# A change to a kernel

A Trainium2 kernel in Tile for eight cores. Each change is traced through the code before it is run; then its result is given, and at the end why.

## The inputs

From the reference program:

~~~python
D_MODEL = 2048
BATCH = 1
SEQ = 256
DEPTH = 2
N_MIXERS = 2
N_GLA = (DEPTH + N_MIXERS - 1) // N_MIXERS
N_NA = DEPTH // N_MIXERS
GRID_W = 64
GLA_HEADS = 4
GLA_DK = D_MODEL // 2
GLA_DV = D_MODEL
GLA_DK_HEAD = GLA_DK // GLA_HEADS
GLA_DV_HEAD = GLA_DV // GLA_HEADS
GLA_GATE_RANK = 16
GLA_GATE_TEMP = 16.0
GLA_CHUNK = 64
NA_HEADS = 16
NA_HEAD_DIM = D_MODEL // NA_HEADS
NA_MAX_KR = 8
NA_KC = 16
NA_NCB = GRID_W // NA_KC
D_FF = 11 * D_MODEL // 4
CONV_W = 3
LN_EPS = 1e-5
RMS_EPS = 1e-6
NEG_INF = -1e9
DEEPNORM_ALPHA = (2.0 * DEPTH) ** 0.25
DEEPNORM_BETA = (8.0 * DEPTH) ** -0.25
kernel_name = "hybrid_gla_natten_convffn_deepnorm"
_drawn_inputs = setup_float32
def setup_float32(seed: int = 0) -> dict:
    key = jax.random.key(0)
    ks = jax.random.split(key, 17)
    f32 = jnp.float32
    def nrm(k, shape, s):
        return jax.random.normal(k, shape, f32) * s
    x = nrm(ks[0], (BATCH, SEQ, D_MODEL), 1.0)
    gla_cols = 2 * GLA_DK + 2 * GLA_DV + 2 * GLA_GATE_RANK
    col = jnp.arange(gla_cols)
    gla_scale = jnp.where((col >= 2 * GLA_DK) & (col < 2 * GLA_DK + GLA_DV), DEEPNORM_BETA, 1.0).astype(f32)
    gla_w_in = nrm(ks[1], (N_GLA, D_MODEL, gla_cols), D_MODEL ** -0.5) * gla_scale
    gla_w_gate_up = nrm(ks[2], (N_GLA, 2, GLA_GATE_RANK, GLA_DK), GLA_GATE_RANK ** -0.5)
    gla_b_gate = nrm(ks[3], (N_GLA, 2, GLA_DK), 0.01)
    gla_norm_g = 1.0 + nrm(ks[4], (N_GLA, GLA_DV_HEAD), 0.02)
    gla_w_out = nrm(ks[5], (N_GLA, GLA_DV, D_MODEL), GLA_DV ** -0.5 * DEEPNORM_BETA)
    na_col = jnp.arange(3 * D_MODEL)
    na_scale = jnp.where(na_col >= 2 * D_MODEL, DEEPNORM_BETA, 1.0).astype(f32)
    na_w_in = nrm(ks[6], (N_NA, D_MODEL, 3 * D_MODEL), D_MODEL ** -0.5) * na_scale
    na_rpb = nrm(ks[7], (N_NA, NA_HEADS, 2 * NA_MAX_KR - 1, 2 * NA_KC - 1), 0.05)
    na_w_out = nrm(ks[8], (N_NA, D_MODEL, D_MODEL), D_MODEL ** -0.5 * DEEPNORM_BETA)
    ffn_w_up = nrm(ks[9], (DEPTH, D_MODEL, 2 * D_FF), D_MODEL ** -0.5)
    ffn_conv_w = nrm(ks[10], (DEPTH, CONV_W, 2 * D_FF), CONV_W ** -0.5)
    ffn_conv_b = nrm(ks[11], (DEPTH, 2 * D_FF), 0.01)
    ffn_w_down = nrm(ks[12], (DEPTH, D_FF, D_MODEL), D_FF ** -0.5 * DEEPNORM_BETA)
    ln_mix_g = 1.0 + nrm(ks[13], (DEPTH, D_MODEL), 0.02)
    ln_mix_b = nrm(ks[14], (DEPTH, D_MODEL), 0.02)
    ln_ffn_g = 1.0 + nrm(ks[15], (DEPTH, D_MODEL), 0.02)
    ln_ffn_b = nrm(ks[16], (DEPTH, D_MODEL), 0.02)
    return {"x": x,
            "gla_w_in": gla_w_in, "gla_w_gate_up": gla_w_gate_up, "gla_b_gate": gla_b_gate,
            "gla_norm_g": gla_norm_g, "gla_w_out": gla_w_out,
            "na_w_in": na_w_in, "na_rpb": na_rpb, "na_w_out": na_w_out,
            "ffn_w_up": ffn_w_up, "ffn_conv_w": ffn_conv_w, "ffn_conv_b": ffn_conv_b, "ffn_w_down": ffn_w_down,
            "ln_mix_g": ln_mix_g, "ln_mix_b": ln_mix_b, "ln_ffn_g": ln_ffn_g, "ln_ffn_b": ln_ffn_b}
def setup_float32(seed=0):
    import zlib
    import numpy as np
    out = dict(_drawn_inputs(seed))
    spreads = {}
    factors = {'gla_b_gate': 8.0, 'gla_norm_g': 25.796, 'na_rpb': 34.051, 'ffn_conv_b': 8.0}
    for name, (base, spread) in spreads.items():
        noise = np.random.default_rng([zlib.crc32(name.encode()), seed]).standard_normal(out[name].shape)
        drawn = base * np.exp(spread * noise) if base else spread * noise
        out[name] = __import__('jax').numpy.asarray(drawn.astype(out[name].dtype))
    for name, factor in factors.items():
        out[name] = (out[name] * factor).astype(out[name].dtype)
    return out
def setup_inputs():
    return {k: jnp.asarray(v).astype(jnp.bfloat16) for k, v in setup_float32(0).items()}
~~~

## The kernel

This version passes the check below.

~~~python
import numpy as np
import ml_dtypes
import concourse.bass as bass
import concourse.tile as tile
from concourse import mybir
from concourse.replica_groups import get_cc_xor_peer_info
BF = mybir.dt.bfloat16
F32 = mybir.dt.float32
A = mybir.AluOpType
AF = mybir.ActivationFunctionType
X = mybir.AxisListType.X
ET = mybir.EngineType
D = 2048
DFF = 5632
ALPHA = 4.0 ** 0.25
RING_A = 18
RING_B = 2
INFLIGHT = 512
GROUP = [list(range(8))]
def input_shard_spec():
    s8 = ("core_a", "core_b", "hbm")
    return {
        "gla_w_out": (None, None, s8),
        "na_w_out": (None, None, s8),
        "ffn_w_down": (None, None, s8),
        "na_rpb": (None, s8, None, None),
    }
def _consts():
    p = np.arange(128)
    ident = np.eye(128, dtype=np.float32)
    flip = np.zeros((128, 128), np.float32)
    for a in range(128):
        flip[a, (a // 64) * 64 + 63 - a % 64] = 1.0
    mf = np.zeros((128, 128), np.float32)
    for s in range(128):
        mf[s, :] = (np.arange(128) >= s)
    mb = 1.0 - mf
    valid = np.zeros((128, 64), np.float32)
    for a in range(128):
        c = 63 - a % 64
        w0 = min(max(c - 8, 0), 48)
        valid[a, w0:w0 + 16] = 1.0
    big = (valid - 1.0) * 1e9
    bfc = np.concatenate([flip, mf, mb, valid, big], axis=1)
    return bfc.astype(ml_dtypes.bfloat16), ident
def kernel(tc, ins, outs):
    nc = tc.nc
    out = outs[0]
    pe, act, dve, pool_e, sp = nc.tensor, nc.scalar, nc.vector, nc.gpsimd, nc.sync
    pid = nc.sync.partition_id()
    bfc_np, ident_np = _consts()
    bfc_d = nc.inline_tensor(bfc_np, name="bfc")
    idf_d = nc.inline_tensor(ident_np, name="idf")
    idb_d = nc.inline_tensor(ident_np.astype(ml_dtypes.bfloat16), name="idb")
    from contextlib import ExitStack
    es = ExitStack()
    with es:
        cp = es.enter_context(tc.sbuf_pool(name="const", bufs=1))
        wpa = es.enter_context(tc.sbuf_pool(name="wringa", bufs=RING_A))
        wpb = es.enter_context(tc.sbuf_pool(name="wringb", bufs=RING_B))
        wk = es.enter_context(tc.sbuf_pool(name="work", bufs=1))
        glast = ExitStack()
        gp = glast.enter_context(tc.sbuf_pool(name="gla", bufs=1))
        pm = es.enter_context(tc.psum_pool(name="pmm", bufs=6))
        pa = es.enter_context(tc.psum_pool(name="paux", bufs=2))
        es.enter_context(tc.manual_schedule(engines={ET.PE, ET.SP, ET.Pool, ET.Activation, ET.DVE}))
        def bank(shape=(128, 258), dt=F32):
            return pm.tile(list(shape), dt, tag="mm", name="mm")
        def aux(shape, dt=F32):
            return pa.tile(list(shape), dt, tag="aux", name="aux")
        def mm(o, l, r, start, stop):
            return pe.matmul(o, l, r, start=start, stop=stop)
        loads = []
        slots = {}
        order = {}
        ring_of = []
        RINGS = {"A": RING_A, "B": RING_B}
        state = {"next": 0, "done": set(), "prefix": 0, "limit": 0, "inflight": 1536, "smalls": False}
        recent = []
        smalls = []
        gate = []
        def sync_dep(inst, on, why):
            tc.add_manual_dep(
                inst.ins, on.ins.name,
                mybir.DependencyInfo(mybir.DependencyClass.Sync, mybir.DependencyReason.DATA),
                reason=why)
        def throttled(inst, kb):
            ahead = 0
            for prev, w in reversed(recent):
                if ahead >= state["inflight"]:
                    sync_dep(inst, prev, "load order")
                    break
                ahead += w
            while gate:
                sync_dep(inst, gate.pop(), "load hold")
            recent.append((inst, kb))
        def small(n=1):
            for _ in range(n):
                if smalls:
                    o_, i_ = smalls.pop(0)
                    sp.dma_start(out=o_, in_=i_)
        def pump(upto=None):
            if upto is not None:
                state["limit"] = order[upto] + 1 if upto in order else len(loads)
            while state["next"] < min(len(loads), state["limit"]):
                nm, ring, parts = loads[state["next"]]
                used = sum(1 for j in range(state["prefix"], state["next"]) if ring_of[j] == ring)
                if used >= RINGS[ring]:
                    break
                if ring == "A":
                    t = wpa.tile([128, 2048], BF, tag="wa", name="wa")
                else:
                    t = wpb.tile([128, 8, 960], BF, tag="wb", name="wb")
                slots[nm] = t
                for dst, src in parts:
                    d_ = dst(t)
                    throttled(sp.dma_start(out=d_, in_=src), int(np.prod(d_.shape)) // 512)
                    if state["smalls"]:
                        small()
                state["next"] += 1
        def done(*names):
            for n in names:
                state["done"].add(order[n])
            while state["prefix"] in state["done"]:
                state["prefix"] += 1
            pump()
        def add_load(nm, parts, ring="A"):
            order[nm] = len(loads)
            ring_of.append(ring)
            loads.append((nm, ring, parts))
        def v8(t):
            return t[:].rearrange("q (r c) -> q r c", r=8)
        def halves(s):
            return [((lambda h: (lambda t: v8(t)[:, 4 * h:4 * h + 4, :]))(h), s[:, 4 * h:4 * h + 4, :]) for h in range(2)]
        def blk256(nm, src_rows):
            for p in range(2):
                add_load(f"{nm}{p}", halves(src_rows(p)))
        def kview(w2d, c0, n):
            return w2d[:, bass.ds(c0, n)].rearrange("(r p q) c -> q p r c", r=8, p=2, q=128)
        gw = ins["gla_w_in"][0]
        hq = pid * 128
        vq, vk = kview(gw, hq, 128), kview(gw, hq + 1024, 128)
        for p in range(2):
            add_load(f"gqk{p}", [
                ((lambda o: (lambda t: v8(t)[:, :, 128 * o:128 * o + 128]))(o), s[:, p]) for o, s in ((0, vq), (1, vk))])
        for nm, c0 in (("gv", pid * 256 + 2048), ("gg", pid * 256 + 4096)):
            v = kview(gw, c0, 256)
            blk256(nm, lambda p, v=v: v[:, p])
        vo = ins["gla_w_out"][0].rearrange("(r p q) c -> q p r c", r=8, p=2, q=128)
        blk256("go", lambda p, v=vo: v[:, p])
        def add_ffn(l):
            up = ins["ffn_w_up"][l]
            for p in range(2):
                for s, nm in ((0, "a"), (1, "b")):
                    add_load(f"u{l}{nm}{p}", halves(kview(up, pid * 704 + s * DFF, 256)[:, p]))
                parts = []
                for k in range(4):
                    for s in range(2):
                        v = kview(up, pid * 704 + s * DFF + 256, 448)[:, p]
                        parts.append(((lambda k, s: (lambda t: t[:, 2 * k:2 * k + 2, 512 * s:512 * s + 448]))(k, s), v[:, 2 * k:2 * k + 2, :]))
                add_load(f"u{l}c{p}", parts, "B")
            dn = ins["ffn_w_down"][l].rearrange("(r x) c -> r x c", r=8)
            for i in range(5):
                add_load(f"d{l}{i}", halves(dn[:, i * 128:i * 128 + 128, :].rearrange("r q c -> q r c")))
            add_load(f"d{l}5", [
                ((lambda j: (lambda t: t[:, 256 * j:256 * j + 256]))(j),
                 dn[:, 640 + 16 * j:656 + 16 * j, :]) for j in range(4)])
        bfc = cp.tile([128, bfc_np.shape[1]], BF, name="bfc")
        flipb = bfc[:, 0:128]
        mfb = bfc[:, 128:256]
        mbb = bfc[:, 256:384]
        validb = bfc[:, 384:448]
        bigb = bfc[:, 448:512]
        identt = cp.tile([128, 128], BF, name="identt")
        identb = identt[:]
        identf = cp.tile([128, 128], F32, name="identf")
        onesb = cp.tile([128, 2], BF, name="onesb")
        pexp = cp.tile([128, 2], F32, name="pexp")
        xtok = gp.tile([128, 2, 2048], BF, name="xtok")
        xot = gp.tile([128, 2, 256], BF, name="xot")
        wlr = gp.tile([128, 16, 32], BF, name="wlr")
        gup = gp.tile([32, 2, 128], BF, name="gup")
        smr = gp.tile([18, 128], BF, name="smr")
        gbr = gp.tile([2, 128], BF, name="gbr")
        cvr = gp.tile([22, 4, 128], BF, name="cvr")
        lnr = gp.tile([128, 128], BF, name="lnr")
        ngc = gp.tile([128, 2], F32, name="ngc")
        fgrow = cp.tile([128, 256], BF, name="fgrow")
        fbrow = cp.tile([128, 256], BF, name="fbrow")
        biasr = [cp.tile([128, 2, 256], BF, name=f"biasr{h}") for h in range(2)]
        dve.memset(gup[:], 0.0)
        dve.memset(onesb[:], 1.0)
        dve.memset(pexp[:], -0.5)
        warm = cp.tile([128, 2], F32, name="warm")
        def preload(f):
            act.activation(warm[:, 0:1], pexp[:, 0:1], f)
        preload(AF.Softplus)
        KH = [gp.tile([128, 1280], BF, name=f"KH{z}") for z in range(2)]
        smb = gp.tile([128, 256], F32, name="smb")
        pool_e.memset(smb[:], 1.0)
        pool_e.memset(smb[:].rearrange("p (c s) -> p c s", s=64)[:, :, 0:1], 0.0)
        for z in range(2):
            pool_e.memset(KH[z][:], 0.0)
        pidp = nc.gpsimd.partition_id()
        x2 = ins["x"][0]
        act.dma_start(out=identb, in_=idb_d[:, :])
        for hh in range(2):
            for t in range(2):
                throttled(sp.dma_start(out=xtok[:, t, 1024 * hh:1024 * hh + 1024],
                                       in_=x2[128 * t:128 * t + 128, 1024 * hh:1024 * hh + 1024]), 256)
        sp.dma_start(out=wlr[:], in_=gw[:, 6144:6176].rearrange("(k q) c -> q k c", q=128))
        pump("gqk0")
        for z in range(2):
            sp.dma_start(out=gup[16 * z:16 * z + 16, z, :], in_=ins["gla_w_gate_up"][0, z, :, bass.ds(hq, 128)])
        sp.dma_start(out=gbr[:], in_=ins["gla_b_gate"][0, :, bass.ds(hq, 128)])
        pump("gqk1")
        state["inflight"] = INFLIGHT
        state["smalls"] = True
        smalls.append((bfc[:], bfc_d[:, :]))
        smalls.append((identf[:], idf_d[:, :]))
        psm = [(smr[16:18, :], ins["gla_norm_g"][0:1, bass.ds((pidp % 2) * 256, 256)].rearrange("l (d q) -> (l d) q", q=128))]
        for i, nm in enumerate(("ln_mix_g", "ln_mix_b", "ln_ffn_g", "ln_ffn_b")):
            psm.append((smr[4 * i:4 * i + 4, :], ins[nm][:, bass.ds(pidp * 256, 256)].rearrange("l (d q) -> l d q", q=128)))
        for i, nm in enumerate(("ln_mix_g", "ln_mix_b", "ln_ffn_g", "ln_ffn_b")):
            smalls.append((lnr[32 * i:32 * i + 32, :], ins[nm].rearrange("l (c q) -> (l c) q", q=128)))
        for l in range(2):
            w, b = ins["ffn_conv_w"][l], ins["ffn_conv_b"][l:l + 1]
            for j0, jn, src in ((0, 3, w), (3, 1, b)):
                for s in range(2):
                    psm.append((cvr[11 * l + 5 * s:11 * l + 5 * s + 5, j0:j0 + jn, :],
                                   src[:, bass.ds(pidp * 704 + s * DFF, 640)].rearrange("j (t q) -> t j q", q=128)))
                    psm.append((cvr[11 * l + 10:11 * l + 11, j0:j0 + jn, 64 * s:64 * s + 64],
                                   src[:, bass.ds(pidp * 704 + s * DFF + 640, 64)].unsqueeze(0)))
        psm.append((xot[:], x2[:, bass.ds(pidp * 256, 256)].rearrange("(t q) c -> q t c", q=128)))
        for o_, i_ in psm:
            pool_e.dma_start(out=o_, in_=i_)
        rp = ins["na_rpb"][0]
        for hd in range(2):
            for i in range(4):
                smalls.append((biasr[hd][64 * (i % 2):64 * (i % 2) + 64, i // 2, :].rearrange("q (j c) -> q j c", j=4),
                               bass.AP(tensor=rp.tensor, offset=hd * 465 + (7 - i) * 31 - 48, ap=[[1, 64], [31, 4], [1, 64]])))
        smalls.append((fgrow[:], ins["ln_ffn_g"][1:2, bass.ds(pid * 256, 256)].to_broadcast([128, 256])))
        smalls.append((fbrow[:], ins["ln_ffn_b"][1:2, bass.ds(pid * 256, 256)].to_broadcast([128, 256])))
        add_ffn(0)
        nw = ins["na_w_in"][0]
        for nm, c0 in (("nq", pid * 256), ("nk", pid * 256 + 2048), ("nv", pid * 256 + 4096)):
            v = kview(nw, c0, 256)
            blk256(nm, lambda p, v=v: v[:, p])
        vo1 = ins["na_w_out"][0].rearrange("(r p q) c -> q p r c", r=8, p=2, q=128)
        blk256("no", lambda p, v=vo1: v[:, p])
        add_ffn(1)
        pump("gg1")
        def wv(nm):
            return v8(slots[nm])
        OG = [wk.tile([128, 8, 256], BF, name=f"OG{p}") for p in range(2)]
        YB = [[cp.tile([128, 8, 272], BF, name=f"Y{s}{p}") for p in range(2)] for s in range(2)]
        YB.append(YB[0])
        STG = [cp.tile([128, 8, 4], F32, name=f"STG{i}") for i in range(3)]
        SSX = cp.tile([128, 2], F32, name="SSX")
        hbuf = [cp.tile([128, 260], BF, name=f"hb{i}") for i in range(4)]
        junk = wk.tile([128, 256], F32, name="junk")
        prm = cp.tile([128, 128], F32, name="prm")
        prma = cp.tile([128, 16], F32, name="prma")
        lnp = cp.tile([128, 128], BF, name="lnp")
        xo = [cp.tile([128, 2, 256], F32, name=f"xo{i}") for i in range(2)]
        xga = cp.tile([128, 2, 256], F32, name="xga")
        y32 = cp.tile([128, 2, 256], F32, name="y32")
        yg = [wk.tile([128, 256], BF, name=f"yg{p}") for p in range(2)]
        ybq = [wk.tile([128, 2, 256], BF, name=f"ybq{p}") for p in range(2)]
        RB = cp.tile([128, 2, 256], F32, name="RB")
        stp = [wk.tile([128, 4], F32, name=f"stp{i}") for i in range(2)]
        es2 = ExitStack()
        def open_coll(n, shared):
            c = es2.enter_context(tc.collective(replica_groups=GROUP, shared_outs=[s[:] for s in shared], sems=n))
            return {"cc": c, "sems": list(c.sems)}
        def bcast(C, dst, src, pattern="R p f -> S p R f", acq=None, sizes=None):
            sem = C["sems"].pop(0)
            inc = C["cc"].remote_dma_broadcast_einops(dst, src, remote_sem=sem, repeat=pattern, **({"sizes": sizes} if sizes else {}))
            inst = C["cc"].last_trigger
            C["cc"].wait_inc(sem, inc, acquire=[dst if acq is None else acq])
            return inst
        def pair_send(C, items):
            sems = [C["sems"].pop(0) for _ in items]
            for arm in tc.SwitchCoreId([ET.Pool]):
                peer = get_cc_xor_peer_info(arm.logical, 1, node_id_4=arm.node_id_4)
                for (dst, src), sem in zip(items, sems):
                    C["cc"].remote_dma(dst, src, remote_sem=sem, pid=peer.peer_pid, routing_id=peer.peer_routing_id,
                                       dma_engine_mask=peer.peer_dma_mask)
            for (dst, src), sem in zip(items, sems):
                C["cc"].wait_inc(sem, 16, acquire=[dst])
        for h in hbuf:
            pool_e.memset(h[:], 0.0)
        ATX = [gp.tile([128, 256], BF, name=f"ATX{i}") for i in range(2)]
        C = open_coll(9, [SSX, OG[0], OG[1], YB[0][0], YB[0][1], STG[0]] + ATX)
        warmb = gp.tile([128, 256], BF, name="warmb")
        dve.memset(warmb[:], 0.0)
        def warm_pe(n):
            ps = bank((128, 256))
            for _ in range(n):
                mm(ps[:], warmb[:, 0:128], warmb[:], True, True)
        warm_pe(13)
        xT = gp.tile([128, 2, 8, 256], BF, name="xT")
        for rr in range(2):
            for p in range(2):
                ps = bank((128, 4, 256), BF)
                for r4 in range(4):
                    r = rr * 4 + r4
                    for t in range(2):
                        pe.transpose(ps[:, r4, 128 * t:128 * t + 128], xtok[:, t, r * 256 + p * 128:r * 256 + p * 128 + 128], identb)
                if p == 0:
                    act.activation(xT[:, p, 4 * rr:4 * rr + 4, :], ps[:], AF.Copy)
                else:
                    dve.tensor_copy(xT[:, p, 4 * rr:4 * rr + 4, :], ps[:])
        lrps = bank((32, 256))
        n = 0
        for rr in range(2):
            for p in range(2):
                for r in range(4 * rr, 4 * rr + 4):
                    mm(lrps[:], wlr[:, 2 * r + p, :], xT[:, p, r, :], n == 0, n == 15)
                    n += 1
        lrT = gp.tile([32, 256], BF, name="lrT")
        dve.tensor_copy(lrT[:], lrps[:])
        tps = aux((128, 2), BF)
        pe.transpose(tps[:], gbr[:], identb[0:2, 0:2])
        bg = gp.tile([128, 2], F32, name="bg")
        dve.tensor_scalar(out=bg[:], in0=tps[:], scalar1=-1.0, scalar2=0.0, op0=A.mult, op1=A.add)
        sps = gp.tile([128, 2, 256], F32, name="sps")
        ps = bank((128, 2, 256))
        for z in range(2):
            mm(ps[:, z, :], gup[:, z, :], lrT[:], True, True)
        for z in range(2):
            act.activation(sps[:, z, :], ps[:, z, :], AF.Softplus, bias=bg[:, z:z + 1], scale=-1.0)
        preload(AF.Exp)
        qkps = [bank((128, 256)) for _ in range(2)]
        for p in range(2):
            for o in range(2):
                for r in range(8):
                    mm(qkps[o][:], wv(f"gqk{p}")[:, r, 128 * o:128 * o + 128], xT[:, p, r, :], p + r == 0, p + r == 8)
        done("gqk0", "gqk1")
        cum = gp.tile([128, 2, 256], F32, name="cum")
        for z in range(2):
            dve.tensor_tensor_scan(out=cum[:, z, :], data0=smb[:], data1=sps[:, z, :], initial=0.0, op0=A.mult, op1=A.add)
        EP = gp.tile([128, 2, 256], F32, name="EP")
        EM = gp.tile([128, 2, 256], F32, name="EM")
        dl = gp.tile([128, 2, 4], F32, name="dl")
        def exps(z):
            act.activation(EP[:, z, :], cum[:, z, :], AF.Exp, scale=-1.0 / 16.0)
            act.activation(EM[:, z, :], cum[:, z, :], AF.Exp, scale=1.0 / 16.0)
            e = 63 if z == 0 else 0
            act.activation(dl[:, z, :].unsqueeze(2), cum[:, z, :].rearrange("p (n s) -> p n s", s=64)[:, :, e:e + 1],
                           AF.Exp, scale=-1.0 / 16.0)
        exps(0)
        c4 = cum[:, 1, :].rearrange("p (n s) -> p n s", s=64)
        s4 = sps[:, 1, :].rearrange("p (n s) -> p n s", s=64)
        tot = gp.tile([128, 4, 1], F32, name="tot")
        dve.tensor_copy(tot[:], c4[:, :, 63:64])
        dve.tensor_tensor(out=s4, in0=s4, in1=c4, op=A.subtract)
        dve.tensor_tensor(out=c4, in0=s4, in1=tot[:].to_broadcast([128, 4, 64]), op=A.add)
        exps(1)
        QD = [gp.tile([128, 256], BF, name=f"QD{z}") for z in range(2)]
        def khv(z, c, lo, hi):
            return KH[z][:, 256 * c + lo:256 * c + hi]
        for z in (1, 0):
            diag = KH[z][:].rearrange("p (c x) -> p c x", x=320)[:, :, 0:64]
            dve.tensor_tensor(out=diag, in0=qkps[1][:].rearrange("p (c x) -> p c x", x=64),
                              in1=EM[:, z, :].rearrange("p (c x) -> p c x", x=64), op=A.mult)
            dve.scalar_tensor_tensor(out=QD[z][:], in0=qkps[0][:], scalar=1.0 / 16.0, in1=EP[:, z, :], op0=A.mult, op1=A.mult)
            for c in range(1, 4):
                if z == 0:
                    dve.tensor_scalar(out=khv(0, c, 0, 64 * c), in0=khv(0, c - 1, 0, 64 * c),
                                      scalar1=dl[:, 0, c - 1:c], scalar2=None, op0=A.mult)
                else:
                    cb = 3 - c
                    lo = 64 * (cb + 1)
                    act.activation(khv(1, cb, lo, 256), khv(1, cb + 1, lo, 256), AF.Copy, scale=dl[:, 1, cb + 1:cb + 2])
        vtok = gp.tile([128, 2, 256], BF, name="vtok")
        def tokproj(nm, ps, p):
            for t in range(2):
                for r in range(8):
                    mm(ps[t][:], xT[:, p, r, 128 * t:128 * t + 128], wv(f"{nm}{p}")[:, r, :], p + r == 0, p + r == 8)
        vps = [bank((128, 256)) for _ in range(2)]
        tokproj("gv", vps, 0)
        SF = bank((128, 2, 256))
        SB = bank((128, 2, 256))
        for z, S in ((0, SF), (1, SB)):
            for st in range(2):
                for c in range(4):
                    if (z == 0 and st == 1 and c < 2) or (z == 1 and st == 0 and c >= 2):
                        continue
                    mm(S[:, st, 64 * c:64 * c + 64], khv(z, c, 128 * st, 128 * st + 128), QD[z][:, 64 * c:64 * c + 64], True, True)
        ATP = gp.tile([128, 2, 256], BF, name="ATP")
        tmpF = gp.tile([128, 2, 128], F32, name="tmpF")
        tmpB = gp.tile([128, 2, 128], F32, name="tmpB")
        act.activation(ATP[:, 0, 128:256], SF[:, 0, 128:256], AF.Copy)
        act.activation(ATP[:, 1, 0:128], SB[:, 1, 0:128], AF.Copy)
        for st in range(2):
            sl = slice(128 * st, 128 * st + 128)
            dve.tensor_tensor(out=tmpF[:, st, :], in0=SF[:, st, sl], in1=mfb, op=A.mult)
        for st in range(2):
            sl = slice(128 * st, 128 * st + 128)
            dve.tensor_tensor(out=tmpB[:, st, :], in0=SB[:, st, sl], in1=mbb, op=A.mult)
        for st in range(2):
            sl = slice(128 * st, 128 * st + 128)
            last = dve.tensor_tensor(out=ATP[:, st, sl], in0=tmpF[:, st, :], in1=tmpB[:, st, :], op=A.add)
        pair_send(C, [(ATX[st][:], ATP[:, st, :]) for st in range(2)])
        gate.append(last)
        pump("go1")
        t1 = aux((128, 18), BF)
        pe.transpose(t1[:], smr[0:18, :], identb[0:18, 0:18])
        tokproj("gv", vps, 1)
        done("gv0", "gv1")
        for t in range(2):
            act.activation(vtok[:, t, :], vps[t][:], AF.Copy)
        act.activation(ngc[:], t1[:, 16:18], AF.Copy)
        act.activation(prm[:, 0:16], t1[:, 0:16], AF.Copy)
        act.activation(prma[:, 0:16], t1[:, 0:16], AF.Copy, scale=ALPHA)
        gps = [bank((128, 256)) for _ in range(2)]
        tokproj("gg", gps, 0)
        AT = gp.tile([128, 2, 256], BF, name="AT")
        for st in range(2):
            dve.tensor_tensor(out=AT[:, st, :], in0=ATX[st][:], in1=ATP[:, st, :], op=A.add)
        OP = [bank((128, 256)) for _ in range(2)]
        ssl = gp.tile([128, 2], F32, name="ssl")
        for t in range(2):
            for st in range(2):
                mm(OP[t][:], AT[:, st, 128 * t:128 * t + 128], vtok[:, st, :], st == 0, st == 1)
            last = act.activation(junk[:], OP[t][:], AF.Square, accum_out=ssl[:, t:t + 1])
        pair_send(C, [(SSX[:], ssl[:])])
        gate.append(last)
        pump("u0b0")
        tokproj("gg", gps, 1)
        done("gg0", "gg1")
        sv = gp.tile([128, 2], F32, name="sv")
        rr_ = gp.tile([128, 2], F32, name="rr_")
        dve.tensor_tensor(out=sv[:], in0=SSX[:], in1=ssl[:], op=A.add)
        dve.tensor_scalar(out=sv[:], in0=sv[:], scalar1=4.0 / 512.0, scalar2=4e-6, op0=A.mult, op1=A.add)
        pool_e.tensor_tensor(out=rr_[:], in0=sv[:], in1=pexp[:], op=A.pow)
        gt = gp.tile([128, 2, 256], F32, name="gt")
        gn = gp.tile([128, 2, 256], F32, name="gn")
        og = gp.tile([128, 2, 256], BF, name="og")
        ogT = gp.tile([128, 2, 256], BF, name="ogT")
        for t in range(2):
            act.activation(gt[:, t, :], gps[t][:], AF.Tanh, scale=0.5)
            dve.scalar_tensor_tensor(out=gn[:, t, :], in0=gt[:, t, :], scalar=1.0, in1=gps[t][:], op0=A.add, op1=A.mult)
            dve.scalar_tensor_tensor(out=og[:, t, :], in0=OP[t][:], scalar=rr_[:, t:t + 1], in1=gn[:, t, :], op0=A.mult, op1=A.mult)
        pso = [aux((128, 256), BF) for _ in range(2)]
        for t in range(2):
            for p in range(2):
                pe.transpose(pso[p][:, 128 * t:128 * t + 128], og[:, t, 128 * p:128 * p + 128], identb)
        act.activation(ogT[:, 0, :], pso[0][:], AF.Copy, scale=ngc[:, 0:1])
        dve.tensor_scalar(out=ogT[:, 1, :], in0=pso[1][:], scalar1=ngc[:, 1:2], scalar2=None, op0=A.mult)
        for p in range(2):
            og_sent = bcast(C, OG[p][:], ogT[:, p, :])
        gate.append(og_sent)
        pump("u0c0")
        def gb_cols(s, kind, l):
            for p in range(2):
                for gb in range(2):
                    c0 = (kind + gb) * 32 + l * 16 + p
                    act.activation(YB[s][p][:, :, 256 + gb:257 + gb], lnp[:, c0:c0 + 15:2].unsqueeze(2), AF.Copy)
        t2 = aux((128, 128), BF)
        pe.transpose(t2[:], lnr[:], identb)
        act.activation(lnp[:], t2[:], AF.Copy)
        def xga_init(src, gcol):
            for p in range(2):
                act.activation(xga[:, p, :], src[:, p, :], AF.Copy, scale=prma[:, gcol + p:gcol + p + 1])
        for p in range(2):
            ps = aux((128, 256), BF)
            for t in range(2):
                pe.transpose(ps[:, 128 * t:128 * t + 128], xot[:, t, 128 * p:128 * p + 128], identb)
            act.activation(xo[0][:, p, :], ps[:], AF.Copy)
        xga_init(xo[0], 0)
        gb_cols(0, 0, 0)
        gb_cols(1, 2, 0)
        def y_first(ps, s, Cc, gcol, xin):
            dve.scalar_tensor_tensor(out=yg[0][:], in0=ps, scalar=prm[:, gcol:gcol + 1], in1=xga[:, 0, :], op0=A.mult, op1=A.add)
            gate.append(bcast(Cc, YB[s][0][:, :, 0:256], yg[0][:], acq=YB[s][0][:]))
            dve.scalar_tensor_tensor(out=y32[:, 0, :], in0=xin[:, 0, :], scalar=ALPHA, in1=ps, op0=A.mult, op1=A.add)
            act.activation(ybq[0][:, 1, :], y32[:, 0, :], AF.Square)
            dve.tensor_copy(ybq[0][:, 0, :], y32[:, 0, :])
        def stats_mm(p):
            ps = aux((128, 4))
            for k in range(2):
                for t in range(2):
                    mm(ps[:, 2 * k + t:2 * k + t + 1], ybq[p][:, k, 128 * t:128 * t + 128], onesb[:, 0:1], True, True)
            return ps
        def y_second(ps, s, Cc, gcol, xin, fill=None):
            dve.scalar_tensor_tensor(out=y32[:, 1, :], in0=xin[:, 1, :], scalar=ALPHA, in1=ps, op0=A.mult, op1=A.add)
            act.activation(ybq[1][:, 1, :], y32[:, 1, :], AF.Square)
            dve.tensor_copy(ybq[1][:, 0, :], y32[:, 1, :])
            if fill is not None:
                fill()
            s0 = stats_mm(0)
            s1 = stats_mm(1)
            dve.tensor_copy(stp[0][:], s0[:])
            dve.scalar_tensor_tensor(out=yg[1][:], in0=ps, scalar=prm[:, gcol + 1:gcol + 2], in1=xga[:, 1, :], op0=A.mult, op1=A.add)
            dve.tensor_tensor(out=stp[1][:], in0=stp[0][:], in1=s1[:], op=A.add)
            bcast(Cc, STG[s][:], stp[1][:])
            gate.append(bcast(Cc, YB[s][1][:, :, 0:256], yg[1][:], acq=YB[s][1][:]))
        sm = {n_: wk.tile([128, 4], F32, name=f"sm_{n_}") for n_ in ("sum", "v", "r")}
        def stats_math(s_):
            s = sm["sum"]
            dve.tensor_reduce(out=s[:], in_=STG[s_][:].rearrange("p r f -> p f r"), axis=X, op=A.add)
            dve.scalar_tensor_tensor(out=sm["v"][:, 0:2], in0=s[:, 0:2], scalar=-1.0 / (D * D), in1=s[:, 0:2], op0=A.mult, op1=A.mult)
            dve.scalar_tensor_tensor(out=sm["v"][:, 2:4], in0=s[:, 2:4], scalar=1.0 / D, in1=sm["v"][:, 0:2], op0=A.mult, op1=A.add)
            dve.tensor_scalar(out=sm["v"][:, 0:2], in0=sm["v"][:, 2:4], scalar1=1e-5, scalar2=None, op0=A.add)
            pool_e.tensor_tensor(out=sm["r"][:, 0:2], in0=sm["v"][:, 0:2], in1=pexp[:], op=A.pow)
            dve.scalar_tensor_tensor(out=sm["r"][:, 2:4], in0=s[:, 0:2], scalar=-1.0 / D, in1=sm["r"][:, 0:2], op0=A.mult, op1=A.mult)
        def stats_bcast():
            ps = aux((128, 4, 128))
            for k in range(4):
                mm(ps[:, k, :], sm["r"][:, k:k + 1].to_broadcast([128, 128]), identf[:], True, True)
            act.activation(RB[:, 0, :], ps[:, 0:2, :].rearrange("p a b -> p (a b)"), AF.Copy)
            dve.tensor_copy(RB[:, 1, :], ps[:, 2:4, :].rearrange("p a b -> p (a b)"))
        def x_pieces():
            res = []
            for p in range(2):
                for k, op in ((0, A.mult), (1, A.add)):
                    res.append((lambda p, k, op: (lambda: pool_e.tensor_tensor(
                        out=y32[:, p, :], in0=y32[:, p, :], in1=RB[:, k, :], op=op)))(p, k, op))
            return res
        def x_finish(dst, gcol, nextg):
            for p in range(2):
                act.activation(dst[:, p, :], y32[:, p, :], AF.Identity, scale=prm[:, gcol + p:gcol + p + 1], bias=prm[:, gcol + 4 + p:gcol + 5 + p])
            if nextg is not None:
                xga_init(dst, nextg)
        def mixer_mm(ps, wname, p, o):
            for r in range(8):
                mm(ps[o][:], wv(f"{wname}{p}")[:, r, 128 * o:128 * o + 128], OG[p][:, r, :], p + r == 0, p + r == 8)
        def mixer_out(Cc, wname, s, gcol, xin, mid, then):
            ps = [bank((128, 256)) for _ in range(2)]
            mixer_mm(ps, wname, 0, 0)
            mixer_mm(ps, wname, 0, 1)
            mixer_mm(ps, wname, 1, 0)
            y_first(ps[0][:], s, Cc, gcol, xin)
            pump(mid)
            mixer_mm(ps, wname, 1, 1)
            y_second(ps[1][:], s, Cc, gcol, xin)
            done(f"{wname}0", f"{wname}1")
            pump(then)
        mixer_out(C, "go", 0, 0, xo[0], "u0b1", "u1b1")
        t3 = aux((128, 4, 22), BF)
        for j in range(4):
            pe.transpose(t3[:, j, :], cvr[:, j, :], identb[0:22, 0:22])
        act.activation(prm[:, 16:104], t3[:].rearrange("p a b -> p (a b)"), AF.Copy)
        es2.close()
        glast.close()
        lp = es.enter_context(tc.sbuf_pool(name="late", bufs=1, reuse_waits="tile"))
        GB = [lp.tile([128, 8, 256], BF, name=f"G{i}") for i in range(5)]
        GB.append(lp.tile([128, 4, 256], BF, name="G5"))
        gT = [lp.tile([128, 256], BF, name=f"gT{i}") for i in range(6)]
        def ep_coeffs(ps, scale=None):
            gb = lp.tile([128, 2], F32, tag="gb", name="gb", bufs=4)
            if scale is None:
                dve.tensor_copy(gb[:], ps[:, 256:258])
            else:
                dve.tensor_scalar(out=gb[:], in0=ps[:, 256:258], scalar1=scale, scalar2=None, op0=A.mult)
            c0 = lp.tile([128, 256], BF, tag="c0", name="c0", bufs=4)
            pool_e.tensor_scalar(out=c0[:], in0=RB[:, 1, :], scalar1=gb[:, 0:1], scalar2=gb[:, 1:2], op0=A.mult, op1=A.add)
            return c0
        hcount = [0]
        def tile_a(ps, col):
            c0 = ep_coeffs(ps)
            u = lp.tile([128, 256], BF, tag="u", name="u", bufs=3)
            dve.tensor_tensor(out=u[:], in0=ps[:, 0:256], in1=RB[:, 0, :], op=A.mult)
            return c0, u, col
        def tile_b(st):
            c0, u, col = st
            h = hbuf[hcount[0] % 4]
            hcount[0] += 1
            dve.tensor_tensor(out=h[:, 2:258], in0=u[:], in1=c0[:], op=A.add)
            v1 = lp.tile([128, 256], BF, tag="v1", name="v1", bufs=3)
            act.activation(v1[:], h[:, 2:258], AF.Identity, scale=prm[:, col + 22:col + 23], bias=prm[:, col + 66:col + 67])
            v0 = lp.tile([128, 256], BF, tag="v0", name="v0", bufs=3)
            act.activation(v0[:], h[:, 1:257], AF.Copy, scale=prm[:, col:col + 1])
            return h, v1, v0, col
        def tile_c(st):
            h, v1, v0, col = st
            v2 = lp.tile([128, 256], BF, tag="v2", name="v2", bufs=3)
            dve.scalar_tensor_tensor(out=v2[:], in0=h[:, 3:259], scalar=prm[:, col + 44:col + 45], in1=v1[:], op0=A.mult, op1=A.add)
            return v2, v0
        def tile_d(st):
            v2, v0 = st
            v3 = lp.tile([128, 256], BF, tag="v3", name="v3", bufs=4)
            dve.tensor_tensor(out=v3[:], in0=v2[:], in1=v0[:], op=A.add)
            return v3
        def ffn_up(l, s, Cc, xdst, gprev, gnext, when=3):
            base = 16 + 11 * l
            def wtile(t, p, r):
                if t < 4:
                    return wv(f"u{l}{'ab'[t % 2]}{p}")[:, r, 128 * (t // 2):128 * (t // 2) + 128]
                c = slots[f"u{l}c{p}"]
                if t < 10:
                    i = t // 2 - 2
                    o = 512 * (t % 2) + 128 * i
                    return c[:, r, o:o + 128]
                return c[:, r, 384:512]
            def col(t):
                return base + (10 if t == 10 else (t % 2) * 5 + t // 2)
            preload(AF.Gelu)
            ps = [bank() for _ in range(6)]
            for t in range(6):
                for r in range(8):
                    mm(ps[t][:], wtile(t, 0, r), YB[s][0][:, r, 0:258], r == 0, False)
                if t == 0:
                    stats_math(s)
                if t == when:
                    stats_bcast()
            va = {}
            def finish(t, st):
                v3 = tile_d(st)
                if t == 10:
                    ga = lp.tile([64, 256], BF, tag="ga", name="ga", bufs=2)
                    act.activation(ga[:], v3[0:64, :], AF.Gelu)
                    dve.tensor_tensor(out=gT[5][0:64, :], in0=ga[:], in1=v3[64:128, :], op=A.mult)
                    for j in range(4):
                        bcast(Cc, GB[5][:, j, :], gT[5][16 * j:16 * j + 16, :], "R p f -> S (R p) f")
                elif t % 2 == 0:
                    ga = lp.tile([128, 256], BF, tag="ga2", name="ga2", bufs=2)
                    act.activation(ga[:], v3[:], AF.Gelu)
                    va[t] = ga
                else:
                    i = t // 2
                    dve.tensor_tensor(out=gT[i][:], in0=va[t - 1][:], in1=v3[:], op=A.mult)
                    bcast(Cc, GB[i][:], gT[i][:])
            pend = None
            xu = x_pieces()
            for t in range(11):
                if t < 6:
                    pst = ps[t]
                    for r in range(8):
                        mm(pst[:], wtile(t, 1, r), YB[s][1][:, r, 0:258], False, r == 7)
                else:
                    pst = bank()
                    for p in range(2):
                        for r in range(8):
                            mm(pst[:], wtile(t, p, r), YB[s][p][:, r, 0:258], p + r == 0, p + r == 8)
                if t == 3:
                    done(f"u{l}a0", f"u{l}b0", f"u{l}a1", f"u{l}b1")
                if t == 10:
                    finish(pend[0], tile_c(pend[1]))
                    pend = None
                st = tile_a(pst, col(t))
                if t > 5 and xu:
                    xu.pop(0)()
                if t in (3, 4):
                    c = slots[f"u{l}c{t - 3}"]
                    pool_e.tensor_copy(c[:, :, 448:512], c[:, :, 896:960])
                if pend is not None:
                    prev = (pend[0], tile_c(pend[1]))
                pend2 = (t, tile_b(st))
                if pend is not None:
                    finish(*prev)
                pend = pend2
            finish(pend[0], tile_c(pend[1]))
            x_finish(xdst, gprev, gnext)
            done(f"u{l}c0", f"u{l}c1")
        DOWN = [(0, 0), (1, 0), (2, 0), (3, 0), (0, 1), (1, 1), (4, 0), (5, 0), (2, 1), (3, 1), (4, 1), (5, 1)]
        DOWN_LAST = [(0, 0), (1, 0), (2, 0), (3, 0), (0, 1), (4, 0), (5, 0), (1, 1), (2, 1), (3, 1), (4, 1), (5, 1)]
        def open_ffn(extra):
            return open_coll(9 + 6, GB + extra)
        es2 = ExitStack()
        with es2:
            C = open_ffn([YB[1][0], YB[1][1], STG[1]])
            ffn_up(0, 0, C, xo[1], 0, 8)
            for hd in range(2):
                b4 = biasr[hd][:].rearrange("q t (j c) -> q (t j) c", c=64)
                pool_e.tensor_tensor(out=b4, in0=b4, in1=validb.unsqueeze(1).to_broadcast([128, 8, 64]), op=A.mult)
                pool_e.tensor_tensor(out=b4, in0=b4, in1=bigb.unsqueeze(1).to_broadcast([128, 8, 64]), op=A.add)
            ps = [bank((128, 256)) for _ in range(2)]
            for i, o in DOWN:
                for r in range(8 if i < 5 else 4):
                    mm(ps[o][:], wv(f"d0{i}")[:, r, 128 * o:128 * o + 128], GB[i][:, r, :], i + r == 0, i == 5 and r == 3)
                if (i, o) == (5, 0):
                    y_first(ps[0][:], 1, C, 8, xo[1])
            ps6 = [bank() for _ in range(6)]
            names = ("nq", "nq", "nk", "nk", "nv", "nv")
            def p0mm(i):
                for r in range(8):
                    mm(ps6[i][:], wv(f"{names[i]}0")[:, r, 128 * (i % 2):128 * (i % 2) + 128], YB[1][0][:, r, 0:258], r == 0, False)
            y_second(ps[1][:], 1, C, 8, xo[1], fill=lambda: p0mm(0))
            done(*[f"d0{i}" for i in range(6)])
        es2 = ExitStack()
        with es2:
            C = open_coll(5, [OG[0], OG[1], YB[2][0], YB[2][1], STG[2]])
            preload(AF.Exp)
            qkv = [lp.tile([128, 256], BF, name=f"qkv{i}") for i in range(6)]
            for i in range(1, 6):
                p0mm(i)
            stats_math(1)
            prb = lp.tile([128, 2, 2, 256], BF, name="prb")
            pT = lp.tile([128, 2, 2, 256], BF, name="pT")
            vt = lp.tile([128, 2, 2, 128], BF, name="vt")
            oT = lp.tile([128, 2, 256], BF, name="oT")
            def p1mm(i):
                for r in range(8):
                    mm(ps6[i][:], wv(f"{names[i]}1")[:, r, 128 * (i % 2):128 * (i % 2) + 128], YB[1][1][:, r, 0:258], False, r == 7)
            ep = {}
            def epi_a(i):
                sc = 128.0 ** -0.5 if i < 2 else None
                c0 = ep_coeffs(ps6[i], sc)
                u = lp.tile([128, 256], BF, tag="u", name="u", bufs=3)
                dve.scalar_tensor_tensor(out=u[:], in0=ps6[i][:, 0:256], scalar=sc or 1.0, in1=RB[:, 0, :], op0=A.mult, op1=A.mult)
                ep[i] = (u, c0)
            def epi_b(i):
                u, c0 = ep[i]
                dve.tensor_tensor(out=qkv[i][:], in0=u[:], in1=c0[:], op=A.add)
            def scores(hd):
                res = []
                for t in range(2):
                    sc_ = bank((128, 256))
                    mm(sc_[:], flipb, biasr[hd][:, t, :], True, False)
                    mm(sc_[:], qkv[hd][:, 128 * t:128 * t + 128], qkv[2 + hd][:], False, True)
                    res.append(sc_)
                return res
            def sm_max(hd, res):
                st = []
                for t in range(2):
                    nmx = lp.tile([128, 1], F32, tag="nmx", name="nmx", bufs=4)
                    dve.tensor_reduce(out=nmx[:], in_=res[t][:], axis=X, op=A.max, negate=True)
                    rs = lp.tile([128, 1], F32, tag="rs", name="rs", bufs=4)
                    ex = lp.tile([128, 256], BF, tag="ex", name="ex", bufs=4)
                    act.activation(ex[:], res[t][:], AF.Exp, bias=nmx[:], accum_out=rs[:])
                    st.append((rs, ex))
                return st
            def sm_norm(hd, st):
                for t in range(2):
                    rs, ex = st[t]
                    dve.reciprocal(rs[:], rs[:])
                    dve.tensor_scalar(out=prb[:, hd, t, :], in0=ex[:], scalar1=rs[:], scalar2=None, op0=A.mult)
            def vtrans(hd):
                psv = aux((128, 256), BF)
                for kt in range(2):
                    pe.transpose(psv[:, 128 * kt:128 * kt + 128], qkv[4 + hd][:, 128 * kt:128 * kt + 128], identb)
                act.activation(vt[:, hd].rearrange("p a b -> p (a b)"), psv[:], AF.Copy)
            def probsT(hd):
                pst = aux((128, 2, 256), BF)
                for kt in range(2):
                    for t in range(2):
                        pe.transpose(pst[:, kt, 128 * t:128 * t + 128], prb[:, hd, t, 128 * kt:128 * kt + 128], identb)
                    if kt == 0:
                        dve.tensor_copy(pT[:, hd, kt, :], pst[:, kt, :])
                    else:
                        act.activation(pT[:, hd, kt, :], pst[:, kt, :], AF.Copy)
            def attend(hd):
                po = bank((128, 256))
                for kt in range(2):
                    mm(po[:], vt[:, hd, kt, :], pT[:, hd, kt, :], kt == 0, kt == 1)
                act.activation(oT[:, hd, :], po[:], AF.Copy)
                bcast(C, OG[hd][:], oT[:, hd, :])
            stats_bcast()
            p1mm(0)
            epi_a(0)
            p1mm(2)
            epi_b(0)
            epi_a(2)
            epi_b(2)
            p1mm(1)
            s0 = scores(0)
            epi_a(1)
            m0 = sm_max(0, s0)
            epi_b(1)
            p1mm(3)
            epi_a(3)
            sm_norm(0, m0)
            epi_b(3)
            p1mm(4)
            probsT(0)
            s1 = scores(1)
            epi_a(4)
            m1 = sm_max(1, s1)
            epi_b(4)
            p1mm(5)
            epi_a(5)
            vtrans(0)
            epi_b(5)
            attend(0)
            sm_norm(1, m1)
            vtrans(1)
            probsT(1)
            attend(1)
            done(*[f"{n_}{p}" for n_ in ("nq", "nk", "nv") for p in range(2)])
            for f in x_pieces():
                f()
            x_finish(xo[0], 8, 2)
            gb_cols(2, 0, 1)
            mixer_out(C, "no", 2, 2, xo[0], None, "end")
        ST2 = [cp.tile([128, 8, 6], F32, name=f"ST2{t}") for t in range(2)]
        OB = OG
        es2 = ExitStack()
        with es2:
            C = open_coll(9 + 7, GB + ST2 + OB)
            ffn_up(1, 2, C, xo[1], 2, None)
            xab = lp.tile([128, 2, 256], BF, name="xab")
            for p in range(2):
                act.activation(xab[:, p, :], xo[1][:, p, :], AF.Copy, scale=ALPHA)
            ps = [bank((128, 256)) for _ in range(2)]
            def tail_stats(t):
                s6 = lp.tile([128, 6], F32, name=f"s6{t}")
                dve.bn_stats(out=s6[:], in_=ps[t][:])
                bcast(C, ST2[t][:], s6[:])
            def tail_out(t):
                q = lp.tile([128, 8], F32, name=f"fin{t}")
                yc = lp.tile([128, 256], F32, name=f"yc{t}")
                dve.bn_aggr(out=q[:, 0:2], in_=ST2[t][:].rearrange("p r f -> p (r f)"))
                dve.tensor_scalar(out=q[:, 2:3], in0=q[:, 1:2], scalar1=1e-5, scalar2=None, op0=A.add)
                pool_e.tensor_tensor(out=q[:, 3:4], in0=q[:, 2:3], in1=pexp[:, 0:1], op=A.pow)
                dve.tensor_scalar(out=q[:, 4:5], in0=q[:, 0:1], scalar1=-1.0, scalar2=None, op0=A.mult)
                dve.scalar_tensor_tensor(out=yc[:], in0=ps[t][:], scalar=q[:, 4:5], in1=fgrow[:], op0=A.add, op1=A.mult)
                ob = lp.tile([128, 256], BF, name=f"ob{t}")
                dve.scalar_tensor_tensor(out=ob[:], in0=yc[:], scalar=q[:, 3:4], in1=fbrow[:], op0=A.mult, op1=A.add)
                n = 1 if t == 0 else 4
                for hh in range(n):
                    w = 128 // n
                    bcast(C, OB[t][w * hh:w * hh + w], ob[w * hh:w * hh + w])
            for i, t in DOWN_LAST:
                tsl = slice(128 * t, 128 * t + 128)
                for r in range(8 if i < 5 else 4):
                    mm(ps[t][:], GB[i][:, r, tsl], wv(f"d1{i}")[:, r, :], i + r == 0, i == 5 and r == 3)
                if i == 4:
                    for p in range(2):
                        mm(ps[t][:, 128 * p:128 * p + 128], xab[:, p, tsl], identb, False, False)
                if i == 5:
                    tail_stats(t)
                    tail_out(t)
            done(*[f"d1{i}" for i in range(6)])
            sp.dma_start(out=out[0, 0:128, :], in_=OB[0][:].rearrange("p r f -> p (r f)"))
            for hh in range(4):
                sp.dma_start(out=out[0, 128 + 32 * hh:160 + 32 * hh, :],
                             in_=OB[1][32 * hh:32 * hh + 32].rearrange("p r f -> p (r f)"))
~~~

## The check

Each version is built for the chip and then run in the instruction-level simulator with its race detector on. The run must end, and the outputs must be finite and agree with the reference within bounds. A version can fail by a data race, a semaphore race, a deadlock, NaN or inf, wrong values, a read of memory that it has not written, or a refusal by the build. The simulator fills memory that was never written with NaN and refuses most reads of bytes that still belong to an earlier tile. Tile gives a tile its slot at its first write; tiles of one tag take their slots in the order in which the code first writes them, while other ready work may be reordered; a deadlock over slots is found when the kernel is built.

## Change 1, to the kernel above

~~~diff
--- before.py
+++ after.py
@@ -292,10 +292,10 @@
             pool_e.memset(h[:], 0.0)
         ATX = [gp.tile([128, 256], BF, name=f"ATX{i}") for i in range(2)]
         C = open_coll(9, [SSX, OG[0], OG[1], YB[0][0], YB[0][1], STG[0]] + ATX)
-        warmb = gp.tile([128, 256], BF, name="warmb")
+        warmb = cp.tile([128, 256], BF, name="warmb")
         dve.memset(warmb[:], 0.0)
-        def warm_pe(n):
-            ps = bank((128, 256))
+        def warm_pe(n, ps=None):
+            ps = bank((128, 256)) if ps is None else ps
             for _ in range(n):
                 mm(ps[:], warmb[:, 0:128], warmb[:], True, True)
         warm_pe(13)
@@ -374,8 +374,8 @@
                     lo = 64 * (cb + 1)
                     act.activation(khv(1, cb, lo, 256), khv(1, cb + 1, lo, 256), AF.Copy, scale=dl[:, 1, cb + 1:cb + 2])
         vtok = gp.tile([128, 2, 256], BF, name="vtok")
-        def tokproj(nm, ps, p):
-            for t in range(2):
+        def tokproj(nm, ps, p, ts=(0, 1)):
+            for t in ts:
                 for r in range(8):
                     mm(ps[t][:], xT[:, p, r, 128 * t:128 * t + 128], wv(f"{nm}{p}")[:, r, :], p + r == 0, p + r == 8)
         vps = [bank((128, 256)) for _ in range(2)]
@@ -415,7 +415,7 @@
         act.activation(prm[:, 0:16], t1[:, 0:16], AF.Copy)
         act.activation(prma[:, 0:16], t1[:, 0:16], AF.Copy, scale=ALPHA)
         gps = [bank((128, 256)) for _ in range(2)]
-        tokproj("gg", gps, 0)
+        tokproj("gg", gps, 0, (0,))
         AT = gp.tile([128, 2, 256], BF, name="AT")
         for st in range(2):
             dve.tensor_tensor(out=AT[:, st, :], in0=ATX[st][:], in1=ATP[:, st, :], op=A.add)
@@ -427,8 +427,10 @@
             last = act.activation(junk[:], OP[t][:], AF.Square, accum_out=ssl[:, t:t + 1])
         pair_send(C, [(SSX[:], ssl[:])])
         gate.append(last)
-        pump("u0b0")
+        pump("u0a0")
+        tokproj("gg", gps, 0, (1,))
         tokproj("gg", gps, 1)
+        warm_pe(6)
         done("gg0", "gg1")
         sv = gp.tile([128, 2], F32, name="sv")
         rr_ = gp.tile([128, 2], F32, name="rr_")
@@ -447,11 +449,12 @@
         for t in range(2):
             for p in range(2):
                 pe.transpose(pso[p][:, 128 * t:128 * t + 128], og[:, t, 128 * p:128 * p + 128], identb)
+        warm_pe(4)
         act.activation(ogT[:, 0, :], pso[0][:], AF.Copy, scale=ngc[:, 0:1])
-        dve.tensor_scalar(out=ogT[:, 1, :], in0=pso[1][:], scalar1=ngc[:, 1:2], scalar2=None, op0=A.mult)
+        last = dve.tensor_scalar(out=ogT[:, 1, :], in0=pso[1][:], scalar1=ngc[:, 1:2], scalar2=None, op0=A.mult)
         for p in range(2):
-            og_sent = bcast(C, OG[p][:], ogT[:, p, :])
-        gate.append(og_sent)
+            bcast(C, OG[p][:], ogT[:, p, :])
+        gate.append(last)
         pump("u0c0")
         def gb_cols(s, kind, l):
             for p in range(2):
@@ -473,8 +476,9 @@
         gb_cols(0, 0, 0)
         gb_cols(1, 2, 0)
         def y_first(ps, s, Cc, gcol, xin):
-            dve.scalar_tensor_tensor(out=yg[0][:], in0=ps, scalar=prm[:, gcol:gcol + 1], in1=xga[:, 0, :], op0=A.mult, op1=A.add)
-            gate.append(bcast(Cc, YB[s][0][:, :, 0:256], yg[0][:], acq=YB[s][0][:]))
+            held = dve.scalar_tensor_tensor(out=yg[0][:], in0=ps, scalar=prm[:, gcol:gcol + 1], in1=xga[:, 0, :], op0=A.mult, op1=A.add)
+            bcast(Cc, YB[s][0][:, :, 0:256], yg[0][:], acq=YB[s][0][:])
+            gate.append(held)
             dve.scalar_tensor_tensor(out=y32[:, 0, :], in0=xin[:, 0, :], scalar=ALPHA, in1=ps, op0=A.mult, op1=A.add)
             act.activation(ybq[0][:, 1, :], y32[:, 0, :], AF.Square)
             dve.tensor_copy(ybq[0][:, 0, :], y32[:, 0, :])
@@ -494,9 +498,10 @@
             s1 = stats_mm(1)
             dve.tensor_copy(stp[0][:], s0[:])
             dve.scalar_tensor_tensor(out=yg[1][:], in0=ps, scalar=prm[:, gcol + 1:gcol + 2], in1=xga[:, 1, :], op0=A.mult, op1=A.add)
-            dve.tensor_tensor(out=stp[1][:], in0=stp[0][:], in1=s1[:], op=A.add)
+            held = dve.tensor_tensor(out=stp[1][:], in0=stp[0][:], in1=s1[:], op=A.add)
             bcast(Cc, STG[s][:], stp[1][:])
-            gate.append(bcast(Cc, YB[s][1][:, :, 0:256], yg[1][:], acq=YB[s][1][:]))
+            bcast(Cc, YB[s][1][:, :, 0:256], yg[1][:], acq=YB[s][1][:])
+            gate.append(held)
         sm = {n_: wk.tile([128, 4], F32, name=f"sm_{n_}") for n_ in ("sum", "v", "r")}
         def stats_math(s_):
             s = sm["sum"]
@@ -529,6 +534,7 @@
                 mm(ps[o][:], wv(f"{wname}{p}")[:, r, 128 * o:128 * o + 128], OG[p][:, r, :], p + r == 0, p + r == 8)
         def mixer_out(Cc, wname, s, gcol, xin, mid, then):
             ps = [bank((128, 256)) for _ in range(2)]
+            warm_pe(6, ps[0])
             mixer_mm(ps, wname, 0, 0)
             mixer_mm(ps, wname, 0, 1)
             mixer_mm(ps, wname, 1, 0)
@@ -742,8 +748,9 @@
                         dve.tensor_copy(pT[:, hd, kt, :], pst[:, kt, :])
                     else:
                         act.activation(pT[:, hd, kt, :], pst[:, kt, :], AF.Copy)
-            def attend(hd):
+            def attend(hd, n):
                 po = bank((128, 256))
+                warm_pe(n, po)
                 for kt in range(2):
                     mm(po[:], vt[:, hd, kt, :], pT[:, hd, kt, :], kt == 0, kt == 1)
                 act.activation(oT[:, hd, :], po[:], AF.Copy)
@@ -774,11 +781,11 @@
             epi_a(5)
             vtrans(0)
             epi_b(5)
-            attend(0)
+            attend(0, 4)
             sm_norm(1, m1)
             vtrans(1)
             probsT(1)
-            attend(1)
+            attend(1, 3)
             done(*[f"{n_}{p}" for n_ in ("nq", "nk", "nv") for p in range(2)])
             for f in x_pieces():
                 f()
~~~

### Trace

**Step 1, hunks in order.**
1. `warmb` moves from pool `gp` to `cp` ([128,256] BF). `warm_pe` takes an optional PSUM tile.
2. `tokproj` gains `ts`.
3. The first `gg` call does only t=0.
4. `pump("u0b0")` becomes `pump("u0a0")`. Then come `gg` p=0 t=1, `gg` p=1, and `warm_pe(6)` on a new `mm` bank.
5. `warm_pe(4)` on another `mm` bank; the og gate moves to the DVE write of `ogT[:, 1, :]`.
6. `y_first` gate becomes the DVE write of `yg[0]`.
7. `y_second` gate becomes the DVE write of `stp[1]`.
8. `mixer_out` writes 6 warm matmuls into `ps[0]`.
9. `attend(hd, n)` writes 4 or 3 warm matmuls into `po`.

**Step 2, `warmb` lifetime.** The "no" mixer and `attend` run after `glast.close()`, when the `gp` bytes pass to `late`. Would they read recycled bytes? The tile is now `warmb = cp.tile(...)`, and `cp` was entered on `es`, which stays open to the end. `dve.memset(warmb[:], 0.0)` fills all 256 columns before the first `warm_pe(13)`, and no other line writes it. All its products are zero and finite.

**Step 3, space, bytes per partition, small tiles padded to 32.** The `cp` total is:
- bfc 1024, identt 256, identf 512, three tiny tiles 96, fgrow and fbrow 1024, biasr 2048: 4960.
- YB 17408, STG 384, SSX 32, hbuf 2176, prm 512, prma 64, lnp 256: 20832.
- xo 4096, xga 2048, y32 2048, RB 2048, ST2 384: 10624.
- With `warmb` 512: 36928.

The rings take 18·4096 + 2·15360 = 104448. `wk` takes 8192 + 1024 + 1024 + 2048 + 64 + 96 = 12448. `late` takes about 53760: G and gT 25600, gb and c0 2176, u/v0/v1/v2 6144, v3 2048, ga pairs 2048, attention tiles 9216 + 3328 including nmx, rs, qkv and ex less the 1024 of rounding kept below, xab and tail about 4224. The attention terms there need recounting.

**Step 4, correction of the attention terms.** qkv 3072, prb 2048, pT 2048, vt 1024, oT 1024, nmx 128, rs 128, ex 2048 give 11520. The `late` sum is 25600 + 2176 + 6144 + 2048 + 2048 + 11520 = 49536, plus xab 1024, s6 and fin 128, yc 2048, ob 1024, which is 53760. The whole is 36928 + 104448 + 12448 + 53760 = 207584. The Trainium skill's SBUF page gives about 208 KiB usable, so about 5,200 bytes remain. The early phase has `gp` at about 49120 without `warmb`, which is smaller than `late`.

**Step 5, split of `gg`.** Does each accumulation group still open once and close once? For t=0, p=0 gives p+r from 0 to 7 (start at 0); later p=1 gives 1 to 8 (stop at r=7). For t=1 the p=0 pass now directly precedes, and `tokproj("gg", gps, 1)` runs t=0 and then t=1. Between the two halves of `gps[0]`, the PE writes OP[0], OP[1] and `gps[1]`, each its own bank tile, so no start flag touches the bank of `gps[0]`. Weights `gg0` and `gg1` are released by `done` only after all of these uses.

**Step 6, `mm` slots, six.** In the order of first writes: warm, xT (four), lrps, gate, qk (two), vps (two), SF, SB, gps0, OP0, OP1, gps1, warm(6), warm(4), mixer (two). Can any first write wait on something behind it?
- OP1 may take the slot of vps0, read by `act.activation(vtok[:, t, :], ...)`. That ACT copy needs only `gv` matmuls earlier on the PE.
- gps1 may take the slot of vps1, read by the same kind of copy.
- warm(6) may take SF's slot; the `ATP` copy and `tmpF` reads are finished before `AT`, on which OP depended.
- warm(4) may take SB's slot, likewise.
- Mixer `ps[0]` may need gps0's readers, `gt` and `gn`, which precede `og` and its transposes.
- Mixer `ps[1]` may need OP0's readers, the Square and `og`.

Of the PE's work, every awaited reader depends only on what comes earlier. Even if both warm tiles and the four live ones are held together, six slots suffice.

**Step 7, warm writes into used tiles.** Do zeros or stale bits leak into results? In `mixer_out` the warm matmuls run with start and stop True on `ps[0]`, and then `mixer_mm(ps, wname, 0, 0)` starts with p+r == 0, overwriting all 256 columns. In `attend`, `kt == 0` starts again. The TensorE page of the Trainium skill says matmuls start and complete in program order, so the real start lands after the last warm write. Shapes are K=128, M=128, N=256 bf16 into F32, matching the (128,256) tile.

**Step 8, `attend` slots.** ps6 fills all six; scores(0), scores(1), po0, po1 follow. The warm write merely becomes `po`'s first write at the same PE place. At `attend(0)` all of `epi_a(0..5)` have been traced, and `sm_max(0)` and `sm_max(1)` have read the scores. None of those readers needs `po`, so no cycle forms.

**Step 9, pump and smalls.** The load order is gqk, gv, gg, go, u0a0, u0b0, u0c0. Smalls number 16: bfc, identf, four lnr, eight biasr, fgrow, fbrow. `pump("gg1")` has eight parts with smalls, covering bfc, identf, all lnr and two biasr. The go loads pop four more, and u0a0 the last two biasr. fgrow and fbrow move to u0b0's parts under `pump("u0c0")`, long before `tail_out`. No read precedes its write in code. u0b0 itself is issued well before `ffn_up`.

**Step 10, gates.** Could an SP load waiting on DVE hold up weights that this DVE instruction needs? The og gate lands on u0b0, while `ogT` needs gg, already issued. `y_first` needs go0 and go1, no0 and no1, or d00..d05, whose `slots[...]` entries must exist earlier in code. `y_second`'s `stp[1]` follows `p0mm(0)`, needing `nq0`, likewise already issued. Each DVE instruction precedes the broadcast it replaces, so the wait becomes weaker. Data ordering of ring slots does not rest on gates: the slot releases of Tile carry it. The removed waits on triggers guarded only load timing; broadcast sources `yg`, `ogT` and `stp` are not written by these loads. `last` and `held` are DVE instructions, the type already gated on after `ATP`.

**Step 11, weighing.** No certain fault and no schedule-dependent one emerged. The riskiest new access is the late read of `warmb` in `attend` and the "no" mixer, closed by `warmb = cp.tile(...)`. Second is the pair of extra `mm` banks, closed by the slot count of step 6. The space margin is modest but positive. The forecast is that the version passes.

Verdict before the run: it passes the check (chance of passing: 91 in 100).

### Result

The version passed the check.

## Why change 1 passed

A near version deadlocked:

~~~text
concourse.bass_interp.DeadlockException: Deadlock detected!
Tile wb_2708 (needed by I-2709, InstDMACopy from kernel.py::117) is waiting for a slot of tag 'wb' (without tag= or offset=, a tile's tag is its name) of pool 'wringb' (bufs=2); all of that tag's slots are held by wb_2108, wb_2213.
If the tiles on a line above must be live at the same time, raise bufs= for their tag or give some of them another tag.
Core 0, ins I-2272, BassTilePoolBoundary (release boundary of pool gla) from kernel.py::553 deadlocked waiting for instruction I-3087, InstMatmult from kernel.py::72 to complete in instruction I-2272
[cut]
~~~

From that version to this one:

~~~diff
--- before.py
+++ after.py
@@ -293,5 +293,5 @@
         ATX = [gp.tile([128, 256], BF, name=f"ATX{i}") for i in range(2)]
         C = open_coll(9, [SSX, OG[0], OG[1], YB[0][0], YB[0][1], STG[0]] + ATX)
-        warmb = gp.tile([128, 256], BF, name="warmb")
+        warmb = cp.tile([128, 256], BF, name="warmb")
         dve.memset(warmb[:], 0.0)
         def warm_pe(n, ps=None):
~~~

The place most likely to break is the reach of `warmb`. `warm_pe(n, po)` in `attend` and `warm_pe(6, ps[0])` in the "no" `mixer_out` read it long after `glast.close()`. `warmb = cp.tile([128, 256], BF, name="warmb")` keeps this right: pool `const` stays open to the end of the kernel.

The near version kept `gp.tile`. Its message names the "release boundary of pool gla", I-2272, waiting for I-3087, a matmul issued by `mm`. That matmul is likely one of the late warm ones; the message does not say which. The rule, from the message, is that a pool's release boundary waits for the accessors of its tiles, those written after the close included. The PE queue holds such a matmul behind FFN and attention work that needs tiles of pool `late`, likely in the bytes that `gla` was to give up, so boundary and matmul wait on each other.

The `wb` line is likely a consequence. wb_2108 and wb_2213 are likely `u0c0` and `u0c1`, released only when `ffn_up(0, ...)` has run, so wb_2708, likely `u1c0`, gets no slot. With `warmb` in `const`, the accessors of `gla` left all come before the close, and the build passes.

On a chip. No chip run of this version is shown, and a pass in the simulator leaves that open.

The trace in hindsight. The forecast was right. Step 2 decided it, quoting `warmb = cp.tile(...)` and noting that `cp` stays open, and step 11 named the late reads in `attend` and the "no" mixer as the riskiest access. The danger it pictured was recycled bytes; the near run shows that the build stops earlier, with the boundary deadlocked. The recounted space sums hold (207584 bytes, about 5,200 to spare), as do the 16 smalls. The pass settles the slot and space doubts of steps 3, 4, 6 and 8 for the build.

To carry over. When an early helper is called again later, check that every tile it reads belongs to a pool still open there. A read after the close makes the pool's release boundary wait on later work, which may itself need the released space.
